# A change to a kernel

A Trainium2 kernel in raw Bass. Each change is traced through the code before it is run; then its result is given, and at the end why.

## The inputs

From the reference program:

~~~python
D_MODEL = 1024
BATCH = 1
SEQ = 512
DEPTH = 4
N_MIXERS = 3
EPS = 1e-6
N_POOL_LAYERS = (DEPTH + 2) // 3
N_GDN_LAYERS = (DEPTH + 1) // 3
N_MLA_LAYERS = DEPTH // 3
POOL_WIDTH = 2 * D_MODEL
POOL_WINDOWS = (2, 4, 8, 16)
POOL_GROUP = POOL_WIDTH // len(POOL_WINDOWS)
GDN_HEADS = 8
GDN_DK = 128
GDN_DV = 256
GDN_CONV = 4
GDN_CHUNK = 64
GDN_QK = GDN_HEADS * GDN_DK
GDN_V = GDN_HEADS * GDN_DV
GDN_CONV_CH = 2 * GDN_QK + GDN_V
GDN_IN = 2 * GDN_QK + 2 * GDN_V + 2 * GDN_HEADS
MLA_HEADS = 16
MLA_NOPE = 128
MLA_ROPE = 64
MLA_V = 128
MLA_Q_LORA = 768
MLA_KV_LORA = 512
MLA_QK = MLA_NOPE + MLA_ROPE
MLA_WIDTH = MLA_HEADS * MLA_V
MLA_IN = MLA_Q_LORA + MLA_KV_LORA + MLA_ROPE + MLA_WIDTH
ROPE_THETA = 10000.0
Q_BLOCK = 128
DEPTH_2 = 2
CHUNK = 64
QBLOCK = 128
MAX_STREAM_OFFSET = 4096
D_SSD = D_MODEL
SSD_HEADDIM = 64
SSD_HEADS = D_SSD // SSD_HEADDIM
SSD_GROUPS = 4
D_STATE = 128
SSD_CONV = 4
SSD_CHUNK = CHUNK
D_CONV = D_MODEL
CONF_KERNEL = 31
DIFF_HEADS = 8
def setup_inputs(seed=0):
    out = dict(first_inputs(seed))
    for name, value in second_inputs(seed + 1).items():
        if name != "x":
            out[name + "_2"] = value
    return out
def setup_inputs(seed=0):
    import zlib
    import numpy as np
    out = dict(_drawn_inputs(seed))
    spreads = {}
    factors = {'pool_scale': 3.197,
     'gdn_norm_g': 4.18,
     'mla_q_norm_g': 8.0,
     'mla_kv_norm_g': 8.0,
     'a_conv_b_2': 2.768,
     'a_d_skip_2': 2.899,
     'a_dw_b_2': 5.383,
     'a_ln_w_2': 4.267,
     'a_ln_b_2': 8.0,
     'c_q_norm_w_2': 5.064,
     'c_k_norm_w_2': 4.475,
     'c_lq1_2': 4.045,
     'c_lk1_2': 7.879,
     'c_lk2_2': 8.0,
     'c_subln_w_2': 3.91}
    for name, (base, spread) in spreads.items():
        noise = np.random.default_rng([zlib.crc32(name.encode()), seed]).standard_normal(out[name].shape)
        drawn = base * np.exp(spread * noise) if base else spread * noise
        out[name] = __import__('jax').numpy.asarray(drawn.astype(out[name].dtype))
    for name, factor in factors.items():
        out[name] = (out[name] * factor).astype(out[name].dtype)
    return out
~~~

## The kernel

This version passes the check below. Parts that the changes do not touch are left out, as marked.

~~~python
import math
from contextlib import ExitStack
import numpy as np
SEQ, D = 512, 1024
P = 128
KD = D // P
EPS = 1e-6
RING = 4
BANKS = 4
SLOT = 1024
DMA_SCRATCH = 1024
LO_PIECE = 256
# ... lines 13 to 25 left out
class Stream:
    def __init__(self, sections):
        self.sec = {}
        slots, banks, tiles, first, next_bank = [0] * RING, [0] * BANKS, 0, 0, 0
# ... lines 30 to 62 left out
        pos, before = s["slot"][j]
# ... lines 64 to 66 left out
    def bank_uses(self, sec, i, j, m):
        s = self.sec[sec]
        b, before, _ = s["tile"][j][m]
        return s["banks0"][b] + before + i * s["per"][1][b]
    def tiles(self, sec, i, j, m):
        s = self.sec[sec]
        _, _, through = s["tile"][j][m]
        return None if through is None else s["tiles0"] + through + i * s["per"][2]
# ... lines 75 to 78 left out
        self.at_start, self.after = [], {x: [] for x in flat}
# ... lines 80 to 99 left out
    def done(self, name):
        self.n += 1
        assert self.counts.setdefault(name, self.n) == self.n, name
        self.counts["per turn"] = max(self.counts.get("per turn", 0), self.n)
        return self.sem, 1
    def of(self, name):
        return self.sem, self.counts.get(name, 1)
    def at(self, name, i=0, ago=0):
        per = self.counts.get("per turn", 1)
        return self.sem, self.counts.get(name, 1) + (i - ago + 1) * per
def program(nc, T, out, counts, layers):
# ... lines 111 to 128 left out
    with top:
# ... lines 130 to 134 left out
        def steps(section, *engines):
            return [Steps(sem(f"{section}_{e}"), counts.setdefault((section, e), {})) for e in engines]
        xT = sb("xT", [P, KD, SEQ])
        xh = sb("xh", [P, KD, SEQ], F32R)
        xl = sb("xl", [P, KD, SEQ], F32R)
# ... lines 140 to 142 left out
        R = sb("R", [P, SEQ])
        Rt = sb("Rt", [P, SEQ])
        sq = sb("sq", [P, 2, SEQ])
        cst = sb("cst", [P, 2 * P])
        ident = cst[:, 0:P]
        ones = cst[:, P:2 * P]
# ... lines 149 to 153 left out
        def wbank(b):
            return psum[:, BANKS + b, :]
# ... lines 156 to 200 left out
        def hi_after(act, sec, i, j, last):
            for nxt in W.ahead(sec, i, j, last):
                slot_hi(act, *nxt)
# ... lines 204 to 212 left out
        def product(pe, sec, i, j, m, hi, lo, waits=None, k0=0, k1=None, between=None):
            q = W.pos(sec, j)
            nk, nm = W.sec[sec]["items"][j]
            b = W.bank(sec, j, m)
            k1 = nk if k1 is None else k1
            if m == k0 == 0:
                pe.wait_ge(lo_ready[q], W.uses(sec, i, j) + 2)
            if k0 == 0:
                pe.wait_ge(bank_taken[b], W.bank_uses(sec, i, j, m) + 1)
            for k in range(k0, k1):
                if waits and waits[k]:
                    pe.wait_ge(*waits[k])
                c = (k * nm + m) * P
                h, l = (hi[k], lo[k]) if isinstance(hi, list) else (hi[:, k, :], lo[:, k, :])
                pe.matmul(gbank(b), whi[:, q, c:c + P], h, start=k == 0, stop=False)
                pe.matmul(gbank(b), whi[:, q, c:c + P], l, start=False, stop=False)
                done = pe.matmul(gbank(b), wlo[:, q, c:c + P], h, start=False, stop=k == nk - 1)
                if k == nk - 1:
                    done.then_inc(*((slot_used[q], 1) if m == nm - 1 else (tile_ready, 1)))
                if between:
                    between(k)
# ... lines 234 to 238 left out
        def tile_taken(sec, i, j, m):
            return bank_taken[W.bank(sec, j, m)], W.bank_uses(sec, i, j, m) + 2
# ... lines 241 to 244 left out
        def loop(eng, n, body, first=False):
# ... lines 246 to 251 left out
        def param(name):
            c0, c1 = PARAMS[name]
            return par[:, c0:c1]
        x_ready = []
        tails = {}
        def load_x(n, j):
# ... lines 258 to 265 left out
                      .then_inc(x_landed[b], 16)
# ... lines 267 to 317 stand in the diff
        def add_tile(dve, sec, i, j, m, t):
            dve.wait_ge(*tile_done(sec, i, j, m))
            dve.tensor_tensor(xT[:, t, :], tile(sec, j, m), xT[:, t, :], ALU.add).then_inc(*taken(sec, j, m))
        def merge(*parts):
            out = {"steps": {}}
            for e in ("sync", "gpsimd", "scalar", "vector", "tensor"):
                fs = [p[e] for p in parts if e in p]
                if fs:
                    out[e] = (lambda fs: lambda eng: [f(eng) for f in fs] and None)(fs)
                ss = [s for p in parts for s in p.get("steps", {}).get(e, [])]
                if ss:
                    out["steps"][e] = ss
            return out
        def pool_layer(n, l):
            nv = norm(n, param(f"norm_g{(0, 3)[l]}"))
            G = D * 2 // 4 // P
# ... lines 334 to 339 left out
            yh = sb(f"pool_yh{n}", [P, 2, G, SEQ], F32R)
            yl = sb(f"pool_yl{n}", [P, 2, G, SEQ], F32R)
# ... lines 342 to 344 left out
            scale = param(f"pool_scale{l}")
            tables_in = sem(f"pool_tables_in{n}")
            ae, ve = steps(f"pool{n}", "scalar", "vector")
            def out_at(g, m):
                return (secs[g + 1], 0, (10 if g < 3 else 0) + m // 2, m % 2)
            def tables(act):
# ... lines 351 to 358 left out
            def scalar(act):
                for g in range(4):
                    ae.turn()
                    for j in range(8):
                        hi_after(act, secs[g], 0, j, True)
                    for m in range(G):
                        act.wait_ge(*tile_taken(secs[g], 0, 4 + m, 0))
                        act.activation(gate[:, m, :], gate[:, m, :], ACT.Silu).then_inc(*ae.done(f"silu {m}"))
# ... lines 367 to 381 stand in the diff
                            nv["first product"](pe, secs[0], 0, 0)
                        else:
                            product(pe, secs[g], 0, j, 0, xh, xl)
# ... lines 385 to 389 left out
            def vector(dve):
# ... lines 391 to 428 left out
                def gated(g, m):
# ... lines 430 to 435 left out
                    dve.wait_ge(*tile_taken(*at))
                    dve.tensor_copy(yh[:, g % 2, m, :], u[:, m, :]).then_inc(*ve.done(f"y hi {m}"))
                    dve.wait_ge(*ve.at(f"y hi {m}", g))
                    dve.tensor_tensor(yl[:, g % 2, m, :], u[:, m, :], yh[:, g % 2, m, :].bitcast(F32), ALU.subtract)\
# ... lines 440 to 448 stand in the diff
                        take_u(g, m)
# ... lines 450 to 459 left out
            x_ready_before = x_ready[-1][-1]
# ... lines 461 to 467 stand in the diff
            before = x_ready[-1][-1]
            def tensor(pe):
                pe.wait_ge(*before)
# ... lines 471 to 495 left out
        def even_layer(n, l):
            S = f"even{n}"
            GROUPS, HG, H, TAPS, EARLY = 4, 4, 16, 31, 13
            PADU = TAPS - 1
            stg = sb("e_stg", [P, 2, 4, SEQ])
# ... lines 501 to 509 left out
            yh = sb("e_yh", [P, 4, SEQ], F32R)
            yl = sb("e_yl", [P, 4, SEQ], F32R)
# ... lines 512 to 530 left out
            sums = gp[:, 0, :, :]
# ... lines 532 to 538 left out
            before = x_ready[-1]
            def glu_at(t, j):
                return 6 * t + j + (t > 1)
            DT = 12
# ... lines 543 to 551 stand in the diff
                return tile_taken(S, 0, j, m)
            def bank(j, m=0):
                return tile(S, j, m)
# ... lines 555 to 558 left out
            def y_rows(i):
                if i == 2:
                    return [y2[:, d, :] for d in range(2)], [y2[:, 2 + d, :] for d in range(2)]
                a = 2 * (i % 2) if i < 2 else 0
                return [yh[:, a + d, :] for d in range(2)], [yl[:, a + d, :] for d in range(2)]
# ... lines 564 to 570 stand in the diff
                        dve.wait_ge(*ve.of(f"summed {m - 2}"))
                    dve.tensor_tensor(sums, a, stg[:, (m - 1) % 2, 0:2, :], ALU.add).then_inc(*ve.done(f"summed {m - 1}"))
            def tail_scalar(act, m):
# ... lines 574 to 593 stand in the diff
                act.wait_ge(*ae.of("ln both"))
                act.activation(Rt[:, :], Rt[:, :], ACT.Exp, scale=-0.5).then_inc(*ae.done("R both"))
                act.wait_ge(*te.of("first norm"))
                act.activation(R[:, :], wbank(0), ACT.Ln, scale=1.0 / (D * EPS), bias=bias[:, 0:1])\
                   .then_inc(*ae.done("ln first"))
                act.wait_ge(*ae.of("ln first"))
                act.activation(R[:, :], R[:, :], ACT.Exp, scale=-0.5).then_inc(*ae.done("R first"))
                for k in range(KD):
# ... lines 602 to 610 stand in the diff
                    if k < KD:
                        dve.scalar_tensor_tensor(out=conv31[:, k, :], in0=xT[:, k, :], scalar=gains[:, k:k + 1],
                                                 in1=Rt[:, :], op0=ALU.mult, op1=ALU.mult).then_inc(*ve.done(f"h {k}"))
                    if k:
                        dve.wait_ge(*ae.of(f"hi {k - 1}"))
                        dve.tensor_tensor(xl[:, k - 1, :], conv31[:, k - 1, :],
                                          xh[:, k - 1, :].bitcast(F32), ALU.subtract).then_inc(*ve.done(f"lo {k - 1}"))
            def residual(dve, k0, k1):
                dve.wait_ge(*ae.of("R first"))
                dve.wait_ge(*ve.of(f"lo {KD - 1}"))
# ... lines 621 to 632 left out
            def tap(dve, c, k):
# ... lines 634 to 637 left out
                if k == 0:
                    dve.wait_ge(*free(glu_at(c // 2, 2 * odd + 1)))
                    if c > 1:
                        dve.wait_ge(*ve.of(f"tap {c - 2} {EARLY - 1}" if odd else f"conv {c - 2}"))
# ... lines 642 to 644 left out
                else:
                    dve.wait_ge(*ve.of(f"tap {c} {k - 1 if odd else k - 2}"))
                    out, old = here, here
                    if k >= (EARLY - 1 if odd else TAPS - 1):
                        out = conv31[:, c, :]
                    if odd and k >= EARLY:
# ... lines 651 to 658 stand in the diff
                a, b = 2 * t, 2 * t + 1
# ... lines 660 to 798 left out
            def conv_silu(act, g, a):
                x = IN_X[a]
                act.wait_ge(*free(in_at(g, a)))
                act.activation(stg[:, g % 2, x, :], stg[:, g % 2, x, :], ACT.Silu,
                               bias=conv[:, 20 * g + 5 * x + 4:20 * g + 5 * x + 5]).then_inc(*ae.done(f"{g} silu {x}"))
# ... lines 804 to 875 left out
            def work_scalar(act, i, between):
# ... lines 877 to 893 left out
                for d in range(2):
                    act.wait_ge(*ve.of(f"{i} y z {d}"))
                    act.activation(ecs[:, d, :], yf[:, d, :], ACT.Square).then_inc(*ae.done(f"{i} y square {d}"))
                act.wait_ge(*te.of(f"{i} y sum 1"))
                act.activation(Rt[:, :], wbank(0), ACT.Ln, scale=1.0 / (2 * P), bias=bias[:, 0:1])\
                   .then_inc(*ae.done(f"{i} ln y"))
                act.wait_ge(*ae.of(f"{i} ln y"))
                act.activation(Rt[:, :], Rt[:, :], ACT.Exp, scale=-0.5).then_inc(*ae.done(f"{i} 1/rms y"))
                between(5)
                hi = y_rows(i)[0]
# ... lines 904 to 910 stand in the diff
                b = i % 2
# ... lines 912 to 914 left out
                for q, dst, name in ((2, xw, "x w"), (0, xd, "x dt")):
                    for h in range(2):
                        dve.wait_ge(*te.of(f"{i} x tokens"))
                        if i and q == 0:
                            dve.wait_ge(*ve.of(f"{i - 1} y lo 1"))
# ... lines 920 to 960 left out
                hi, lo = y_rows(i)
# ... lines 962 to 1014 left out
            def tensor(pe):
# ... lines 1016 to 1032 left out
                for a in range(6):
                    product(pe, S, 0, in_at(0, a), 0, xh, xl)
                def pieces(g):
                    for a in range(6):
                        for k in range(0, KD, 2):
# ... lines 1038 to 1047 stand in the diff
                    for _ in range(count):
                        next(rest, None)
# ... lines 1050 to 1056 left out
                work_tensor(pe, GROUPS - 1, lambda count: fill(rest, count), lambda: ln_var(pe))
# ... lines 1058 to 1067 stand in the diff
                for t in range(GROUPS):
# ... lines 1069 to 1088 left out
                def turn(i):
                    def between(p):
# ... lines 1091 to 1101 stand in the diff
                for i in range(GROUPS - 1):
                    turn(i)
# ... lines 1104 to 1111 stand in the diff
                            for k in (2 * p - 4, 2 * p - 3):
                                ln_hi(act, k)
                    if p == 5:
                        for k in (6, 7):
# ... lines 1116 to 1125 stand in the diff
                small_work = dt_vector(dve)
# ... lines 1127 to 1130 left out
                for _ in small_work:
# ... lines 1132 to 1166 stand in the diff
                        if p > 4:
# ... lines 1168 to 1174 left out
                    if p == 8:
# ... lines 1176 to 1194 stand in the diff
            pre = sb("pre", [P, 4, 3 + SEQ])
            gp = sb("gp", [P, 2, SEQ])
            gs = sb("gs", [P, 2, SEQ])
            stg = sb("stg", [P, 4, SEQ])
# ... lines 1199 to 1210 left out
            NA = sb("NA", [P, 2, NCH, P])
            NB = sb("NB", [P, 2, NCH, P])
            yh = sb("gyh", [P, 2, SEQ], F32R)
            yl = sb("gyl", [P, 2, SEQ], F32R)
# ... lines 1215 to 1221 left out
            S = NA[:, 0, :, :].rearrange("p c n -> p (c n)").rearrange("p (b v) -> p b v", b=2)
# ... lines 1223 to 1512 left out
            def work_vector(dve, i, evac, fill):
# ... lines 1514 to 1612 left out
                for d in range(2):
                    dve.wait_ge(*ve.at(f"y hi {d}", i))
                    dve.tensor_tensor(yl[:, d, :], yf[:, d, :], yh[:, d, :].bitcast(F32), ALU.subtract)\
                       .then_inc(*ve.done(f"y lo {d}"))
            def pieces(pe, s, i):
                for t in range(6):
                    for k in range(KD):
                        product(pe, s, i, t, 0, xh, xl, None, k, k + 1)
                        yield
# ... lines 1622 to 1627 stand in the diff
                    dve.wait_ge(*tile_done(s, i, *at))
                    dve.tensor_tensor(xT[:, m, :], tile(s, *at), xT[:, m, :], ALU.add).then_inc(*taken(s, *at))
# ... lines 1630 to 1649 left out
            def scalar(act):
# ... lines 1651 to 1656 left out
                def turn(i, last):
# ... lines 1658 to 1662 left out
                    for j in (6, 7):
                        hi_after(act, sec, i, j, last)
# ... lines 1665 to 1670 stand in the diff
                for t in range(4):
# ... lines 1672 to 1677 left out
                def turn(i, last):
# ... lines 1679 to 1688 left out
                    for m in range(4, 8):
# ... lines 1690 to 1697 stand in the diff
            def sync(sp):
                for s in (gate_sec, first_sec, sec, last_sec):
                    load_slots(s)(sp)
            def gpsimd(pool):
                for s in (gate_sec, first_sec, sec, last_sec):
                    split_slots(s)(pool)
# ... lines 1704 to 1710 stand in the diff
                dve.tensor_copy(a, pos_i).then_inc(*st.done("pos"))
# ... lines 1712 to 1714 left out
                dve.tensor_scalar(k, a, 1.0 / (2 * math.pi), ROUND, ALU.mult, ALU.add).then_inc(*st.done("turns a"))
# ... lines 1716 to 1729 left out
        def mla_layer(n, l):
            nv = norm(n, param("norm_g2"))
            c_sec, first_sec, sec, last_sec = f"mla_c{n}", f"mla_first{n}", f"mla{n}", f"mla_last{n}"
            PAIRS, CQ, CKV = 8, 6, 4
# ... lines 1734 to 1762 left out
            yh = sb("myh", [P, 2, SEQ], F32R)
            yl = sb("myl", [P, 2, SEQ], F32R)
# ... lines 1765 to 1776 left out
            def c_vector(dve):
# ... lines 1778 to 1786 left out
                def operand(t):
                    q = t >= CKV
                    hi, lo = (qh[:, t - CKV, :], ql[:, t - CKV, :]) if q else (kh[:, t, :], kl[:, t, :])
# ... lines 1790 to 1859 left out
            def in_pieces(pe, s, i, waits=False):
                for t, (j, m) in enumerate(TILES):
                    nk = W.sec[s]["items"][j][0]
                    hi, lo = (kh, kl) if j < 2 else (qh, ql) if j < 5 else (xh, xl)
# ... lines 1864 to 1961 left out
            def work_vector(dve, i, evac):
# ... lines 1963 to 1985 left out
                for hd in range(2):
# ... lines 1987 to 1997 left out
                    dve.tensor_copy(yh[:, hd, :], prob[:, hd, 0:SEQ]).then_inc(*ve.done(f"y hi {hd}"))
                    dve.wait_ge(*ve.at(f"y hi {hd}", i))
                    dve.tensor_tensor(yl[:, hd, :], prob[:, hd, 0:SEQ], yh[:, hd, :].bitcast(F32), ALU.subtract)\
                       .then_inc(*ve.done(f"y lo {hd}"))
                evac(0)
                evac(1)
# ... lines 2004 to 2009 stand in the diff
                    pass
# ... lines 2011 to 2021 left out
            def scalar(act):
# ... lines 2023 to 2031 left out
                def turn(i, last):
# ... lines 2033 to 2037 left out
                    for j in (7, 8):
                        hi_after(act, sec, i, j, last)
# ... lines 2040 to 2045 stand in the diff
                for x in range(2):
                    evac_gate(dve, first_sec, 0, x)
                prep_vector(dve, first_sec, 0, 0)
                def turn(i, last):
                    work_vector(dve, i, lambda x: evac_gate(dve, sec, i, x))
                    prep_vector(dve, sec, i, i + 1)
                    for j in (7, 8):
# ... lines 2053 to 2060 stand in the diff
                act.dma_start(mk[:, :, :], T["mla_masks"].rearrange("p (k n) -> p k n", k=2)).then_inc(pos_in, 16)
            def sync(sp):
                for s in (c_sec, first_sec, sec, last_sec):
                    load_slots(s)(sp)
            def gpsimd(pool):
                for s in (c_sec, first_sec, sec, last_sec):
                    split_slots(s)(pool)
# ... lines 2068 to 2076 stand in the diff
            LAM0 = 0.8 - 0.6 * math.exp(-0.3 * 1)
# ... lines 2078 to 2096 left out
            yh = sb("o_yh", [P, 2, SEQ], F32R)
            yl = sb("o_yl", [P, 2, SEQ], F32R)
# ... lines 2099 to 2390 left out
            def tables(act):
# ... lines 2392 to 2397 left out
            def gpsimd(pool):
                for s in (first_sec, sec, last_sec):
                    split_slots(s)(pool)
# ... lines 2401 to 2407 stand in the diff
        small = []
        small.append((cst[:, :], T["consts"]))
        small.append((par[:, :], T["params"]))
# ... lines 2411 to 2465 left out
SLOTS = {
    "pool": [("pool_g0_", 1, [(8, 1)] * 8 + [(4, 2)] * 2)] +
            [(f"pool_g{g}_", 1, [(8, 1)] * 8 + [(4, 2)] * 6) for g in (1, 2, 3)] + [("pool_g4_", 1, [(4, 2)] * 4)],
    "gdn": [("gdn_ba", 1, [(8, 1)]), ("gdn_first", 1, [(8, 1)] * 6), ("gdn", 7, [(8, 1)] * 6 + [(2, 4)] * 2),
# ... lines 2470 to 2476 stand in the diff
def tiles(w, n=P):
    for c in range(0, w.shape[1], n):
        yield w[:, c:c + n]
def slot_sources(kind, l, A):
# ... lines 2481 to 2522 left out
    if kind == "even":
# ... lines 2524 to 2531 left out
        for g in range(4):
            yield w[:, 2048 + g * 128:2048 + (g + 1) * 128]
# ... lines 2534 to 2542 stand in the diff
            for c in (2048, 1024, 0, 3072):
                yield from tiles(w[:, c + t * 256:c + (t + 1) * 256])
        yield from heads(0)
# ... lines 2546 to 2608 left out
    at, parts = 0, small_parameters(A)
# ... lines 2610 to 2660 left out
~~~

## The check

Each version is built for the chip and then run in the instruction-level simulator with its race detector on. The run must end, and the outputs must be finite and agree with the reference within bounds. A version can fail by a data race, a semaphore race, a deadlock, NaN or inf, wrong values, a read of memory that it has not written, or a refusal by the build. The simulator fills memory that was never written with NaN and refuses most reads of bytes that still belong to an earlier tile.

## Change 1, to the kernel above

~~~diff
--- before.py
+++ after.py
@@ -267,51 +267,87 @@
             def tensor(pe):
                 for k in range(KD):
                     pe.wait_ge(x_landed[k * BLOCKS // KD], 16)
-                    if k >= BANKS:
-                        pe.wait_ge(*ve.at(f"x {k - BANKS}"))
+                    if k >= 3:
+                        pe.wait_ge(*ve.at(f"x {k - 3}"))
                     for t in range(NCH):
-                        last = pe.transpose(wbank(k % BANKS)[:, t * P:(t + 1) * P],
+                        last = pe.transpose(wbank(1 + k % 3)[:, t * P:(t + 1) * P],
                                             xin[:, t, k * P:(k + 1) * P], ident)
                     last.then_inc(*te.done(f"x {k}"))
             def vector(dve):
                 for k in range(KD):
                     dve.wait_ge(*te.at(f"x {k}"))
-                    dve.tensor_copy(xT[:, k, :], wbank(k % BANKS)).then_inc(*ve.done(f"x {k}"))
+                    dve.tensor_copy(xT[:, k, :], wbank(1 + k % 3)).then_inc(*ve.done(f"x {k}"))
             x_ready.append([ve.at(f"x {k}") for k in range(KD)])
             return {"sync": sync, "tensor": tensor, "vector": vector, "steps": {"tensor": [te], "vector": [ve]}}
-        def norm(n, gain):
+        def norm(n, gain, summed=False):
             ae, te, ve = steps(f"norm{n}", "scalar", "tensor", "vector")
-            before = x_ready[-1][-1]
+            before = x_ready[-1]
+            then = []
+            emitted = {"scalar": 0, "vector": 0, "tensor": 0}
+            def tile_scalar(act, m):
+                emitted["scalar"] = m + 1
+                act.wait_ge(*before[m])
+                act.activation(xh[:, m, :], xT[:, m, :], ACT.Copy, scale=gain[:, m:m + 1]).then_inc(*ae.done(f"hi {m}"))
+                if m >= 2:
+                    act.wait_ge(*(ve.of(f"summed {max(1, m - 2)}") if summed else te.of(f"sum {m - 2}")))
+                act.activation(sq[:, m % 2, :], xT[:, m, :], ACT.Square).then_inc(*ae.done(f"square {m}"))
+            def lo(dve, k):
+                dve.wait_ge(*before[k])
+                dve.wait_ge(*ae.of(f"hi {k}"))
+                dve.scalar_tensor_tensor(out=xl[:, k, :], in0=xT[:, k, :], scalar=gain[:, k:k + 1],
+                                         in1=xh[:, k, :].bitcast(F32), op0=ALU.mult, op1=ALU.subtract)\
+                   .then_inc(*ve.done(f"lo {k}"))
+            def tile_vector(dve, m):
+                emitted["vector"] = m + 1
+                if m:
+                    lo(dve, m - 1)
+                if summed and m >= 2:
+                    dve.wait_ge(*ae.of(f"square {m - 1}"))
+                    if m > 2:
+                        dve.wait_ge(*ve.of(f"summed {m - 2}"))
+                    dve.tensor_tensor(Rt[:, :], sq[:, 0, :] if m == 2 else Rt[:, :], sq[:, (m - 1) % 2, :], ALU.add)\
+                       .then_inc(*ve.done(f"summed {m - 1}"))
+            def sum_squares(pe, k):
+                emitted["tensor"] = k + 1
+                pe.wait_ge(*ae.of(f"square {k}"))
+                pe.matmul(wbank(0), ones, sq[:, k % 2, :], start=k == 0, stop=k == KD - 1).then_inc(*te.done(f"sum {k}"))
+            def tile_tensor(pe, m):
+                if not summed and m >= 3:
+                    sum_squares(pe, m - 3)
             def scalar(act):
-                act.wait_ge(*before)
-                for k in range(KD):
-                    if k >= 2:
-                        act.wait_ge(*te.at(f"sum {k - 2}"))
-                    act.activation(sq[:, k % 2, :], xT[:, k, :], ACT.Square).then_inc(*ae.done(f"square {k}"))
-                act.wait_ge(*te.at(f"sum {KD - 1}"))
+                for m in range(emitted["scalar"], KD):
+                    tile_scalar(act, m)
+                for load in then:
+                    load(act)
+                act.wait_ge(*te.of(f"sum {KD - 1}"))
                 act.activation(Rt[:, :], wbank(0), ACT.Ln, bias=bias[:, 0:1], scale=1.0 / D)\
                    .then_inc(*ae.done("ln"))
-                act.wait_ge(*ae.at("ln"))
+                act.wait_ge(*ae.of("ln"))
                 act.activation(R[:, :], Rt[:, :], ACT.Exp, scale=-0.5).then_inc(*ae.done("R"))
-            def sum_squares(pe, k):
-                pe.wait_ge(*ae.at(f"square {k}"))
-                pe.matmul(wbank(0), ones, sq[:, k % 2, :], start=k == 0, stop=k == KD - 1)\
-                  .then_inc(*te.done(f"sum {k}"))
             def first_product(pe, sec, i, j):
-                product(pe, sec, i, j, 0, xh, xl, [ve.at(f"lo {k}") for k in range(KD)],
-                        between=lambda k: sum_squares(pe, k))
+                first = emitted["tensor"]
+                def between(k):
+                    if not summed and k >= first:
+                        sum_squares(pe, k)
+                for k in range(KD):
+                    product(pe, sec, i, j, 0, xh, xl, [ve.of(f"lo {k}") for k in range(KD)], k, k + 1)
+                    between(k)
+                if summed:
+                    pe.wait_ge(*ve.of(f"summed {KD - 2}"))
+                    pe.matmul(wbank(0), ones, Rt[:, :], start=True, stop=False)
+                    pe.wait_ge(*ae.of(f"square {KD - 1}"))
+                    pe.matmul(wbank(0), ones, sq[:, (KD - 1) % 2, :], start=False, stop=True)\
+                      .then_inc(*te.done(f"sum {KD - 1}"))
             def vector(dve):
-                dve.wait_ge(*before)
-                for k in range(KD):
-                    dve.tensor_scalar(xh[:, k, :], xT[:, k, :], gain[:, k:k + 1], None, ALU.mult)\
-                       .then_inc(*ve.done(f"hi {k}"))
-                    dve.wait_ge(*ve.at(f"hi {k}"))
-                    dve.scalar_tensor_tensor(out=xl[:, k, :], in0=xT[:, k, :], scalar=gain[:, k:k + 1],
-                                             in1=xh[:, k, :].bitcast(F32), op0=ALU.mult, op1=ALU.subtract)\
-                       .then_inc(*ve.done(f"lo {k}"))
-                dve.wait_ge(*ae.at("R"))
-            return {"scalar": scalar, "vector": vector, "steps": {"scalar": [ae], "tensor": [te], "vector": [ve]},
-                    "first product": first_product}
+                for m in range(emitted["vector"], KD):
+                    tile_vector(dve, m)
+                lo(dve, KD - 1)
+                dve.wait_ge(*ae.of("R"))
+            tails[n] = {"scalar": tile_scalar, "vector": tile_vector, "tensor": tile_tensor}
+            return {"scalar": scalar, "vector": vector, "first product": first_product, "then": then}
+        def behind(engine, eng, n, m):
+            if n + 1 in tails:
+                tails[n + 1][engine](eng, m)
         def add_to_x(dve, sec, i, j, tiles):
             for m, t in enumerate(tiles):
                 add_tile(dve, sec, i, j, m, t)
@@ -367,15 +403,16 @@
                     for j in range(8, len(W.sec[secs[g]]["items"])):
                         hi_after(act, secs[g], 0, j, True)
                 for j in range(4):
+                    for m in (2 * j, 2 * j + 1):
+                        behind("scalar", act, n, m)
                     hi_after(act, secs[4], 0, j, True)
-                    for m in (2 * j, 2 * j + 1):
-                        if n + 1 in tails:
-                            tails[n + 1]["scalar"](act, m)
             def tensor(pe):
                 def out_products(g):
                     for m in range(KD):
                         product(pe, *out_at(g, m), yh[:, g % 2], yl[:, g % 2],
                                 [ve.at(f"y lo {k}", g) for k in range(G)])
+                        if g == 3:
+                            behind("tensor", pe, n, m)
                 for g in range(4):
                     for j in range(8):
                         if g == j == 0:
@@ -440,9 +477,9 @@
                        .then_inc(*ve.done(f"y lo {m}"))
                 def add_out(g):
                     for m in range(KD):
+                        if g == 3:
+                            behind("vector", dve, n, m)
                         add_tile(dve, *out_at(g, m), m)
-                        if g == 3 and n + 1 in tails:
-                            tails[n + 1]["vector"](dve, m)
                 for g in range(4):
                     ve.turn()
                     for m in range(G):
@@ -461,7 +498,8 @@
             x_ready.append([tile_taken(*out_at(3, m)) for m in range(KD)])
             me = {"sync": sync, "gpsimd": gpsimd, "scalar": scalar, "tensor": tensor, "vector": vector,
                   "steps": {"scalar": [ae], "vector": [ve]}}
-            return merge({"scalar": tables}, nv, me)
+            nv["then"].append(tables)
+            return merge(nv, me)
         def store_x(n, l):
             y = sb("y", [P, 2, D])
             te, ve = steps("store_x", "tensor", "vector")
@@ -543,9 +581,9 @@
             def in_at(g, x):
                 return 25 + 6 * g + x
             IN_X = (2, 3, 0, 1)
-            def out_at(first, m):
-                return (S, 0, first + m // 2, m % 2)
-            OUT01, OUTB, OUT23 = 49, 53, 61
+            def out3_at(m):
+                return (S, 0, OUT3 + m // 4, m % 4)
+            OUTA, OUT3, OUTB = 49, 57, 59
             def done(j, m=0):
                 return tile_done(S, 0, j, m)
             def free(j, m=0):
@@ -564,7 +602,7 @@
             def tail_vector(dve, m):
                 if m == 0:
                     dve.tensor_tensor(gains[:, :], g1, g2, ALU.mult).then_inc(*ve.done("gains"))
-                if m >= 2:
+                if 2 <= m < KD - 1:
                     dve.wait_ge(*ae.of(f"squares {m - 1}"))
                     a = stg[:, 0, 0:2, :] if m == 2 else sums
                     if m > 2:
@@ -574,20 +612,28 @@
                 act.wait_ge(*before[m])
                 if m >= 2:
                     act.wait_ge(*ve.of(f"summed {max(1, m - 2)}"))
-                act.activation(stg[:, m % 2, 0, :], xT[:, m, :], ACT.Square, scale=math.sqrt(EPS))\
-                   .then_inc(*ae.done(f"scaled {m}"))
+                if m < KD - 1:
+                    act.activation(stg[:, m % 2, 0, :], xT[:, m, :], ACT.Square, scale=math.sqrt(EPS))\
+                       .then_inc(*ae.done(f"scaled {m}"))
                 act.activation(stg[:, m % 2, 1, :], xT[:, m, :], ACT.Square, scale=g1[:, m:m + 1])\
                    .then_inc(*ae.done(f"squares {m}"))
+            def tail_tensor(pe, m):
+                if m == KD - 2:
+                    pe.wait_ge(*ve.of(f"summed {KD - 3}"))
+                    pe.matmul(wbank(1), ones, sums[:, 0, :], start=True, stop=False)
+                    pe.matmul(wbank(1), ones, sums[:, 1, :], start=False, stop=False)
             def sums_tensor(pe):
-                last = KD - 1
-                pe.wait_ge(*ve.of(f"summed {last - 1}"))
-                pe.matmul(wbank(1), ones, sums[:, 0, :], start=True, stop=False)
-                pe.matmul(wbank(1), ones, sums[:, 1, :], start=False, stop=False)
+                b = (KD - 2) % 2
+                pe.wait_ge(*ae.of(f"squares {KD - 2}"))
+                for q in range(2):
+                    pe.matmul(wbank(1), ones, stg[:, b, q, :], start=False, stop=False)
+                pe.wait_ge(*ae.of(f"squares {KD - 1}"))
+                pe.matmul(wbank(1), ones, stg[:, 1 - b, 1, :], start=False, stop=False)
+                pe.wait_ge(*ve.of("scaled last"))
+                pe.matmul(wbank(1), ones, stg[:, 1 - b, 0, :], start=False, stop=True).then_inc(*te.done("both norms"))
                 pe.matmul(wbank(0), ones, sums[:, 0, :], start=True, stop=False)
-                pe.wait_ge(*ae.of(f"squares {last}"))
-                pe.matmul(wbank(1), ones, stg[:, last % 2, 0, :], start=False, stop=False)
-                pe.matmul(wbank(1), ones, stg[:, last % 2, 1, :], start=False, stop=True).then_inc(*te.done("both norms"))
-                pe.matmul(wbank(0), ones, stg[:, last % 2, 0, :], start=False, stop=True).then_inc(*te.done("first norm"))
+                pe.matmul(wbank(0), ones, stg[:, b, 0, :], start=False, stop=False)
+                pe.matmul(wbank(0), ones, stg[:, 1 - b, 0, :], start=False, stop=True).then_inc(*te.done("first norm"))
             def norms_scalar(act):
                 act.wait_ge(*te.of("both norms"))
                 act.activation(Rt[:, :], wbank(1), ACT.Ln, scale=1.0 / D, bias=bias[:, 4:5]).then_inc(*ae.done("ln both"))
@@ -602,9 +648,12 @@
                     act.wait_ge(*ve.of(f"h {k}"))
                     act.activation(xh[:, k, :], conv31[:, k, :], ACT.Copy).then_inc(*ae.done(f"hi {k}"))
             def norms_vector(dve):
+                dve.wait_ge(*before[KD - 1])
+                dve.wait_ge(*ve.of(f"summed {KD - 3}"))
+                dve.scalar_tensor_tensor(out=stg[:, (KD - 1) % 2, 0, :], in0=xT[:, KD - 1, :], scalar=EPS,
+                                         in1=xT[:, KD - 1, :], op0=ALU.mult, op1=ALU.mult).then_inc(*ve.done("scaled last"))
                 dve.memset(ue[:, :, 0:PADU], 0.0).then_inc(*ve.done("pads of ue"))
                 dve.memset(uk[:, :, 0:PADU], 0.0).then_inc(*ve.done("pads of uk"))
-                dve.wait_ge(*before[KD - 1])
                 dve.wait_ge(*ve.of("pads of uk"))
                 dve.wait_ge(*ae.of("R both"))
                 for k in range(KD + 1):
@@ -651,8 +700,9 @@
                         old = conv31[:, c, :]
                     dve.scalar_tensor_tensor(out=out, in0=src[:, k:k + SEQ], scalar=w, in1=old, op0=ALU.mult,
                                              op1=ALU.add).then_inc(*ve.done(f"tap {c} {k}"))
-            def late_taps(dve, a, k0, k1):
-                for k in range(k0, k1):
+            def late_taps(dve, q0, q1):
+                for q in range(q0, q1):
+                    a, k = 1 + 4 * (q // (TAPS - EARLY)), EARLY + q % (TAPS - EARLY)
                     tap(dve, a, k)
                     tap(dve, a + 2, k)
             def glu_vector(dve, t, other):
@@ -904,7 +954,7 @@
                 for d in range(2):
                     act.wait_ge(*ve.of(f"{i} y {d}"))
                     if i == 3:
-                        act.wait_ge(*done(OUT01 + 3, 1))
+                        act.wait_ge(*done(OUTA + KD - 1))
                     act.activation(hi[d], yf[:, d, :], ACT.Copy).then_inc(*ae.done(f"{i} y hi {d}"))
             def work_vector(dve, i, between):
                 csc = slice(4 * i, 4 * i + 4)
@@ -1038,10 +1088,11 @@
                             product(pe, S, 0, in_at(g, a), 0, xh, xl, None, k, k + 2)
                             yield
                 def end_pieces():
-                    hi, lo = [yh[:, k, :] for k in range(4)], [yl[:, k, :] for k in range(4)]
+                    hi = [yh[:, k, :] for k in range(4)] + y_rows(2)[0]
+                    lo = [yl[:, k, :] for k in range(4)] + y_rows(2)[1]
                     for m in range(KD):
-                        for k in (0, 2):
-                            product(pe, *out_at(OUT01, m), hi, lo, [ve.of(f"{k // 2} y lo {k % 2}") for k in range(4)],
+                        for k in (0, 2, 4):
+                            product(pe, S, 0, OUTA + m, 0, hi, lo, [ve.of(f"{k // 2} y lo {k % 2}") for k in range(6)],
                                     k, k + 2)
                             yield
                 def fill(rest, count):
@@ -1058,10 +1109,10 @@
                 for _ in rest:
                     pass
                 for m in range(KD):
+                    product(pe, *out3_at(m), *y_rows(3), [ve.of(f"3 y lo {k}") for k in range(2)])
+                for m in range(KD):
                     product(pe, S, 0, OUTB + m, 0, xh, xl, [ve.of(f"yb lo {k}") for k in range(KD)])
-                hi, lo = y_rows(2)[0] + y_rows(3)[0], y_rows(2)[1] + y_rows(3)[1]
-                for m in range(KD):
-                    product(pe, *out_at(OUT23, m), hi, lo, [ve.of(f"{2 + k // 2} y lo {k % 2}") for k in range(4)])
+                    behind("tensor", pe, n, m)
             def scalar(act):
                 act.dma_start(mU[:, :], T["gdn_masks"][:, 0:P]).then_inc(mask_in, 16)
                 norms_scalar(act)
@@ -1091,11 +1142,12 @@
                         if 1 <= p <= 4:
                             hi_after(act, S, 0, in_at(i + 1, p - 1), True)
                             first_tap(act, i + 1, p - 1)
+                        if p == 4:
+                            for a in range(4):
+                                conv_silu(act, i + 1, a)
                         if p == 5:
                             hi_after(act, S, 0, in_at(i + 1, 4), True)
                     work_scalar(act, i, between)
-                    for a in range(4):
-                        conv_silu(act, i + 1, a)
                     z_silu(act, i + 1, 0)
                     hi_after(act, S, 0, in_at(i + 1, 5), True)
                     z_silu(act, i + 1, 1)
@@ -1104,8 +1156,9 @@
                 def last_between(p):
                     if p == 0:
                         ln_scalar(act, 1)
+                    for m in {1: (0, 1), 2: (2,), 3: (3, 4), 4: (5,), 5: (6,)}.get(p, ()):
+                        hi_after(act, S, 0, OUTA + m, True)
                     if 1 <= p <= 4:
-                        hi_after(act, S, 0, OUT01 + p - 1, True)
                         for k in (2 * p - 2, 2 * p - 1):
                             ln_silu(act, k)
                         if p > 1:
@@ -1116,10 +1169,12 @@
                             ln_hi(act, k)
                 ln_scalar(act, 0)
                 work_scalar(act, GROUPS - 1, last_between)
+                hi_after(act, S, 0, OUTA + 7, True)
+                for m in range(2):
+                    hi_after(act, S, 0, OUT3 + m, True)
                 for m in range(KD):
+                    behind("scalar", act, n, m)
                     hi_after(act, S, 0, OUTB + m, True)
-                for m in range(4):
-                    hi_after(act, S, 0, OUT23 + m, True)
             def vector(dve):
                 norms_vector(dve)
                 residual(dve, 0, 3)
@@ -1132,35 +1187,28 @@
                     pass
                 for a in range(4):
                     other_taps(dve, 0, a)
-                    late_taps(dve, 1, EARLY + 5 * a, min(EARLY + 5 * a + 5, TAPS))
                 def turn(i):
-                    k = EARLY + 6 * i
                     def between(p):
-                        if p == 1:
-                            late_taps(dve, 5, k, k + 1)
                         if 3 <= p <= 6:
                             other_taps(dve, i + 1, p - 3)
-                            late_taps(dve, 5, k + p - 2, k + p - 1)
-                        if p == 7:
-                            late_taps(dve, 5, k + 5, k + 6)
+                        first, count = {0: (0, 1), 1: (1, 1), 2: (2, 1), 3: (3, 1), 4: (4, 2), 5: (6, 1), 6: (7, 2),
+                                        7: (9, 3)}.get(p, (0, 0))
+                        late_taps(dve, 12 * i + first, 12 * i + first + count)
                     work_vector(dve, i, between)
                 for i in range(GROUPS - 1):
                     turn(i)
-                def add(first, m):
-                    add_tile(dve, *out_at(first, m), m)
                 def last_between(p):
                     if p == 0:
                         for k in range(KD):
                             ln_centered(dve, k)
                     if p == 2:
-                        add(OUT01, 0)
-                        add(OUT01, 1)
+                        for m in range(2):
+                            add_tile(dve, S, 0, OUTA + m, 0, m)
                     if 3 <= p <= 6:
                         ln_normed(dve, 2 * p - 6)
                         ln_normed(dve, 2 * p - 5)
-                        if p < 6:
-                            add(OUT01, 2 * p - 4)
-                            add(OUT01, 2 * p - 3)
+                        for m in {3: (2, 3), 4: (4,), 5: (5,), 6: (6,)}[p]:
+                            add_tile(dve, S, 0, OUTA + m, 0, m)
                         if p > 3:
                             ln_y(dve, 2 * p - 8)
                             ln_y(dve, 2 * p - 7)
@@ -1176,19 +1224,21 @@
                         for k in (6, 7):
                             ln_lo(dve, k)
                 work_vector(dve, GROUPS - 1, last_between)
+                add_tile(dve, S, 0, OUTA + 7, 0, 7)
                 for m in range(KD):
+                    add_tile(dve, *out3_at(m), m)
+                for m in range(KD):
+                    behind("vector", dve, n, m)
                     add_tile(dve, S, 0, OUTB + m, 0, m)
-                for m in range(KD):
-                    add(OUT23, m)
             def sync(sp):
                 load_slots(S)(sp)
             def gpsimd(pool):
                 split_slots(S)(pool)
-            tails[n] = {"scalar": tail_scalar, "vector": tail_vector}
-            x_ready.append([tile_taken(*out_at(OUT23, m)) for m in range(KD)])
+            tails[n] = {"scalar": tail_scalar, "vector": tail_vector, "tensor": tail_tensor}
+            x_ready.append([tile_taken(S, 0, OUTB + m, 0) for m in range(KD)])
             return {"sync": sync, "gpsimd": gpsimd, "scalar": scalar, "tensor": tensor, "vector": vector}
         def gdn_layer(n, l):
-            nv = norm(n, param("norm_g1"))
+            nv = norm(n, param("norm_g1"), True)
             gate_sec, first_sec, sec, last_sec = f"gdn_ba{n}", f"gdn_first{n}", f"gdn{n}", f"gdn_last{n}"
             H, DK = 8, 128
             DV = 256
@@ -1622,6 +1672,8 @@
             def out_tensor(pe, s, i, h, j):
                 for m in range(KD):
                     product(pe, s, i, j + m // 4, m % 4, yh, yl, [ve.at(f"y lo {k}", h) for k in range(2)])
+                    if s == last_sec:
+                        behind("tensor", pe, n, m)
             def adds_of(dve, s, i, j):
                 def add(m):
                     at = (j + m // 4, m % 4)
@@ -1665,6 +1717,8 @@
                 loop(act, H - 1, turn)
                 work_scalar(act, H - 1, lambda k: None)
                 for j in (0, 1):
+                    for m in range(4 * j, 4 * j + 4):
+                        behind("scalar", act, n, m)
                     hi_after(act, last_sec, 0, j, True)
             def vector(dve):
                 gate_vector(dve)
@@ -1690,8 +1744,9 @@
                         add(m)
                 loop(dve, H - 1, turn)
                 work_vector(dve, H - 1, lambda t: None, lambda: None)
-                for j in (0, 1):
-                    add_to_x(dve, last_sec, 0, j, range(4 * j, 4 * j + 4))
+                for m in range(KD):
+                    behind("vector", dve, n, m)
+                    add_tile(dve, last_sec, 0, m // 4, m % 4, m)
             def tables(act):
                 act.wait_ge(*x_ready_before)
                 act.dma_start(masks[:, :, :], T["gdn_masks"].rearrange("p (k n) -> p k n", k=6)).then_inc(masks_in, 16)
@@ -1704,7 +1759,8 @@
             x_ready.append([tile_taken(last_sec, 0, m // 4, m % 4) for m in range(KD)])
             me = {"sync": sync, "gpsimd": gpsimd, "scalar": scalar, "tensor": tensor, "vector": vector,
                   "steps": {"scalar": [ab, ap_, ae], "tensor": [tb, tp, te], "vector": [vbs, vp, ve]}}
-            return merge({"scalar": tables}, nv, me)
+            nv["then"].append(tables)
+            return merge(nv, me)
         def rotary_tables(dve, act, st, sa, which, pos_i, cosT, sinT, tmp, inv, engine):
             a, k, m = tmp
             if engine == "vector":
@@ -2004,6 +2060,8 @@
             def out_tensor(pe, s, i, h, j):
                 for m in range(KD):
                     product(pe, s, i, j + m // 4, m % 4, yh, yl, [ve.at(f"y lo {k}", h) for k in range(2)])
+                    if s == last_sec:
+                        behind("tensor", pe, n, m)
             def tensor(pe):
                 c_tensor(pe)
                 for _ in in_pieces(pe, first_sec, 0, True):
@@ -2040,6 +2098,8 @@
                 loop(act, PAIRS - 1, turn)
                 work_scalar(act, PAIRS - 1, lambda t: None, lambda j: None)
                 for j in (0, 1):
+                    for m in range(4 * j, 4 * j + 4):
+                        behind("scalar", act, n, m)
                     hi_after(act, last_sec, 0, j, True)
             def vector(dve):
                 c_vector(dve)
@@ -2053,8 +2113,9 @@
                         add_to_x(dve, sec, i, j, range(4 * (j - 7), 4 * (j - 7) + 4))
                 loop(dve, PAIRS - 1, turn)
                 work_vector(dve, PAIRS - 1, lambda x: None)
-                for j in (0, 1):
-                    add_to_x(dve, last_sec, 0, j, range(4 * j, 4 * j + 4))
+                for m in range(KD):
+                    behind("vector", dve, n, m)
+                    add_tile(dve, last_sec, 0, m // 4, m % 4, m)
             def tables(act):
                 act.wait_ge(*x_ready_before)
                 act.dma_start(pos_i, T["positions"].to_broadcast([P, SEQ])).then_inc(pos_in, 16)
@@ -2068,9 +2129,10 @@
             x_ready.append([tile_taken(last_sec, 0, m // 4, m % 4) for m in range(KD)])
             me = {"sync": sync, "gpsimd": gpsimd, "scalar": scalar, "tensor": tensor, "vector": vector,
                   "steps": {"scalar": [ab, ap_, ae], "tensor": [tb, tp, te], "vector": [vbs, vp, ve]}}
-            return merge({"scalar": tables}, nv, me)
+            nv["then"].append(tables)
+            return merge(nv, me)
         def odd_layer(n, l):
-            nv = norm(n, param("c_norm_w"))
+            nv = norm(n, param("c_norm_w"), True)
             first_sec, sec, last_sec = f"odd_first{n}", f"odd{n}", f"odd_last{n}"
             PAIRS = 4
             SCALE = 64 ** -0.5
@@ -2401,7 +2463,8 @@
             x_ready.append([tile_taken(last_sec, 0, m // 4, m % 4) for m in range(KD)])
             me = {"sync": sync, "gpsimd": gpsimd, "scalar": scalar, "tensor": tensor, "vector": vector,
                   "steps": {"scalar": [ab, ap_, ae], "tensor": [tb, tp, te], "vector": [vbs, vp, ve]}}
-            return merge({"scalar": tables}, nv, me)
+            nv["then"].append(tables)
+            return merge(nv, me)
         STAGE = {"load": load_x, "pool": pool_layer, "gdn": gdn_layer, "mla": mla_layer, "even": even_layer,
                  "odd": odd_layer, "store": store_x}
         stages = []
@@ -2470,7 +2533,7 @@
             ("gdn_last", 1, [(2, 4)] * 2)],
     "mla": [("mla_c", 1, [(8, 1)] * 11), ("mla_first", 1, MLA_IN), ("mla", 7, MLA_IN + [(2, 4)] * 2),
             ("mla_last", 1, [(2, 4)] * 2)],
-    "even": [("even", 1, [(8, 1)] * 49 + [(4, 2)] * 4 + [(8, 1)] * 8 + [(4, 2)] * 4)],
+    "even": [("even", 1, [(8, 1)] * 49 + [(6, 1)] * 8 + [(2, 4)] * 2 + [(8, 1)] * 8)],
     "odd": [("odd_first", 1, [(8, 1)] * 8), ("odd", 3, [(8, 1)] * 7 + [(2, 4)] * 2 + [(8, 1)]),
             ("odd_last", 1, [(2, 4)] * 2)],
 }
@@ -2534,9 +2597,9 @@
             yield w[:, 2560 + g * 128:2560 + (g + 1) * 128]
             yield from tiles(w[:, 1024 + g * 256:1024 + (g + 1) * 256])
             yield from tiles(w[:, g * 256:(g + 1) * 256])
-        yield from tiles(out[0:512], 256)
+        yield from tiles(out[0:768])
+        yield from tiles(out[768:1024], 512)
         yield from tiles(out[1024:2048])
-        yield from tiles(out[512:1024], 256)
     if kind == "odd":
         w, out = A["c_w_in_2"][l], A["c_w_out_2"][l]
         def heads(t):
~~~

### Trace

1. The diff, hunk by hunk.
- load_x: transposes move to `wbank(1 + k % 3)`, freed after 3.
- norm: split into `tile_scalar` / `tile_vector` / `tile_tensor`, registered in `tails[n]`. ScalarE writes `xh`, VectorE writes `xl`; the `summed` form adds squares into `Rt`. `behind` emits layer n+1's piece inside layer n.
- pool: `behind` around the g == 3 outputs; `tables` moves into `then`.
- even: outputs become OUTA (49, eight of `(6, 1)`), OUT3 (57, two of `(2, 4)`) and OUTB (59, eight of `(8, 1)`). `tail_tensor` and "scaled last" are new, and late taps and `conv_silu` move. `x_ready` becomes the OUTB tiles.
- gdn, mla: `behind` in `out_tensor`, scalar and vector at `last_sec`.
- gdn and odd norms take `summed=True`. SLOTS and slot_sources follow.

2. load_x. For k=0,1,2 the banks are 1,2,3; k=3 returns to bank 1 and waits `ve.at("x 0")`, the copy out of that bank; k=7 uses bank 2 and waits x 4, which also used bank 2. This matches the modulus.

3. Slots of even. 49 + 8 + 2 + 8 = 67 items. A `(6, 1)` item holds 6*128 = 768 columns and `(2, 4)` holds 1024; SLOT is 1024. Sources: `tiles(out[0:768])` gives 8, `tiles(out[768:1024], 512)` gives 2, `tiles(out[1024:2048])` gives 8. The order is that of 49, 57, 59. The contraction of OUTA has six rows of y: `yh` 0..3 plus `y_rows(2)`, six names in the wait list. It agrees.

4. y rows reused. `y_rows(3)` is `yh[:, 2..3]`, which OUTA reads as group 1. ScalarE waits `done(OUTA + KD - 1)` before writing hi for i == 3, and PE completes matmuls in order, so all OUTA reads are past. The lo follows the hi. Does this wait hang? OUTA+7 needs the bank of OUTA+3, added at p == 3, ahead of the final y. The exact `fill` counts are left out, but `for _ in rest` finishes the pieces without needing y 3.

5. Unsummed norm in a tail (mla after gdn, pool after mla). PE emits sum m-3 after product m: m=3 gives sum 0, m=7 gives sum 4. `first` is then 5, and `between` emits 5, 6, 7. ScalarE square 3 waits sum 1, emitted after product 4; product 4 needs the bank of add 0; DVE reaches add 0 at once. Square 7 waits sum 5, which needs lo 0..5 and square 5, all ahead of it. No cycle appears.

6. Summed norm. Squares 0 and 1 go to `sq[0]`, `sq[1]`; `summed 1` at m=2 reads both; square 2 and square 3 wait it; square 4 waits `summed 2`, which read `sq[:, 0]`. The last is `summed 6` at m=7, then PE adds `Rt` and `sq[:, 1]` of square 7. Values total eight squares. "ln" overwrites `Rt` only after `sum 7`. Closed.

7. The even layer's own tail behind pool. `summed 5` is issued at m=6 on DVE before add 6, and `tail_tensor` m=6 waits it after product 6. "scaled last" writes `stg[:, 1, 0]`, whose older content (scaled 5) was consumed by `summed 5`, which is waited. Squares 6 sits in `stg[:, 0]`, squares 7 in `stg[:, 1, 1]`. Bank 1 has one start and one stop. Sound.

8. Now `xh` and `xl` as targets of a tail. `tile_scalar` does `act.wait_ge(*before[m])` and then writes `xh[:, m, :]`. Is every earlier PE read of that tile finished? In pool, the readers of `xh` are the input products, which PE issues before the outputs of g == 3; a taken output m proves those reads complete. In gdn and mla, the `last_sec` outputs read `yh`, `yl`, so the same reasoning closes it.

9. In even the last outputs are different: `product(pe, S, 0, OUTB + m, 0, xh, xl, [ve.of(f"yb lo {k}") ...])`. Each of the eight products reads `xh[:, 0..7, :]` and `xl[:, 0..7, :]`. The new order is OUT3, then OUTB, and `x_ready` holds `tile_taken(S, 0, OUTB + m, 0)`. The layer behind even, odd, now registers a norm in `tails`, since `norm` ends with `tails[n] = ...`. The stage list is left out, but the second program has DEPTH_2 = 2 and the stages `even` and `odd`; the odd norm's `summed` tail is what even's `behind` calls can reach.

10. First trip. ScalarE runs `behind("scalar", act, n, 0)`: it waits for add OUTB+0 to be taken, then writes `xh[:, 0, :]` with odd's gain times x. Add OUTB+0 proves only product OUTB+0 done. PE goes on with OUTB+1, whose k=0 step reads `h = hi[:, 0, :]` of the same `xh`, under waits on `yb lo`, its slot and its bank. None of these waits looks at odd's `hi 0`, and `hi 0` waits on nothing from product 1. Nothing orders the pair.

11. Middle trip. DVE runs `behind("vector", dve, n, 1)`: lo 0 writes `xl[:, 0, :]` before add OUTB+1. Products 1, 2, 3 may read `xl[:, 0]` at any moment around that, because their banks need no add of tile 0 or later. With four banks, product 5 reuses the bank freed by add 1, so it starts after lo 0 and certainly reads odd's `xh[:, 0]`, `xl[:, 0]` in place of yb.

12. Could some other wait hold ScalarE back? Odd's square 0 and square 1 wait nothing more; `hi_after(act, S, 0, OUTB + m)` comes after each tile and cannot protect tile 0. Could even own a separate `xh`? `norms_scalar` writes `xh[:, k, :]`, and the layer's input products use `xh, xl`, the names made once in `program`; the part of even's allocations that is printed creates `e_yh` and `e_yl` only. The old order ended on OUT23, which read y rows, and odd had no tail; both protections left with this change.

13. Forecast. The overwrite of `xh[:, 0]` and `xl[:, 0]` under products OUTB+1 to OUTB+3 is an unordered write and read of SBUF, present on every schedule. Wrong values, from product 5 on at the latest, would follow as well, but the race detector should meet the unordered pair first. The build and the earlier layers show no fault on the printed lines.

Verdict before the run: it fails with a data race (chance of passing: 5 in 100).

### Result

The version failed with a data race.

~~~text
RaceCondition: Single-core race (core 0)
WRITE(xh) without proper synchronization with prior op READ(xh) which is PE instruction #9299, but this WRITE is only synchronized with PE instructions through #9296.
Prior Instruction I-17383 :  PE Matmult out=[dt.float32@psum_set+1536:[[4096, 128], [1, 512]]] in=[dt.float32r@xh_set:[[4096, 128], [1, 512]], dt.float32r@wlo_set:[[4096, 128], [1, 128]]] start_tensor_calc=False stop_tensor_calc=False tile_size=(128, 128) tile_position=(0, 0) 
Current Instruction I-3962 : ACT Activation wait:S[bank_taken2]>=118 out=[dt.float32r@xh_set:[[4096, 128], [1, 512]]] in=[dt.float32@xT_set:[[4096, 128], [1, 512]], 0, dt.float32@par_set+213:[[639, 128], [1, 1]], 0] func=ActivationFunctionType.Copy  update:S[norm6_scalar]++1
~~~

## Trying a fix

Step 10 found it. `norm6_scalar` is odd's `hi 0`, released by `bank_taken2>=118` for OUTB+0, covering PE #9296; #9299 is OUTB+1's k=0 `wlo` matmul on `xh`, in bank 3. Ending on OUT3, which reads only y rows, also covers step 11's `xl`.

~~~diff
--- before.py
+++ after.py
@@ -584,5 +584,5 @@
             def out3_at(m):
                 return (S, 0, OUT3 + m // 4, m % 4)
-            OUTA, OUT3, OUTB = 49, 57, 59
+            OUTA, OUTB, OUT3 = 49, 57, 65
             def done(j, m=0):
                 return tile_done(S, 0, j, m)
@@ -1110,7 +1110,7 @@
                     pass
                 for m in range(KD):
+                    product(pe, S, 0, OUTB + m, 0, xh, xl, [ve.of(f"yb lo {k}") for k in range(KD)])
+                for m in range(KD):
                     product(pe, *out3_at(m), *y_rows(3), [ve.of(f"3 y lo {k}") for k in range(2)])
-                for m in range(KD):
-                    product(pe, S, 0, OUTB + m, 0, xh, xl, [ve.of(f"yb lo {k}") for k in range(KD)])
                     behind("tensor", pe, n, m)
             def scalar(act):
@@ -1171,9 +1171,10 @@
                 work_scalar(act, GROUPS - 1, last_between)
                 hi_after(act, S, 0, OUTA + 7, True)
-                for m in range(2):
-                    hi_after(act, S, 0, OUT3 + m, True)
                 for m in range(KD):
-                    behind("scalar", act, n, m)
                     hi_after(act, S, 0, OUTB + m, True)
+                for j in range(2):
+                    for m in range(4 * j, 4 * j + 4):
+                        behind("scalar", act, n, m)
+                    hi_after(act, S, 0, OUT3 + j, True)
             def vector(dve):
                 norms_vector(dve)
@@ -1227,8 +1228,8 @@
                 add_tile(dve, S, 0, OUTA + 7, 0, 7)
                 for m in range(KD):
-                    add_tile(dve, *out3_at(m), m)
+                    add_tile(dve, S, 0, OUTB + m, 0, m)
                 for m in range(KD):
                     behind("vector", dve, n, m)
-                    add_tile(dve, S, 0, OUTB + m, 0, m)
+                    add_tile(dve, *out3_at(m), m)
             def sync(sp):
                 load_slots(S)(sp)
@@ -1236,5 +1237,5 @@
                 split_slots(S)(pool)
             tails[n] = {"scalar": tail_scalar, "vector": tail_vector, "tensor": tail_tensor}
-            x_ready.append([tile_taken(S, 0, OUTB + m, 0) for m in range(KD)])
+            x_ready.append([tile_taken(*out3_at(m)) for m in range(KD)])
             return {"sync": sync, "gpsimd": gpsimd, "scalar": scalar, "tensor": tensor, "vector": vector}
         def gdn_layer(n, l):
@@ -2534,5 +2535,5 @@
     "mla": [("mla_c", 1, [(8, 1)] * 11), ("mla_first", 1, MLA_IN), ("mla", 7, MLA_IN + [(2, 4)] * 2),
             ("mla_last", 1, [(2, 4)] * 2)],
-    "even": [("even", 1, [(8, 1)] * 49 + [(6, 1)] * 8 + [(2, 4)] * 2 + [(8, 1)] * 8)],
+    "even": [("even", 1, [(8, 1)] * 49 + [(6, 1)] * 8 + [(8, 1)] * 8 + [(2, 4)] * 2)],
     "odd": [("odd_first", 1, [(8, 1)] * 8), ("odd", 3, [(8, 1)] * 7 + [(2, 4)] * 2 + [(8, 1)]),
             ("odd_last", 1, [(2, 4)] * 2)],
@@ -2599,6 +2600,6 @@
             yield from tiles(w[:, g * 256:(g + 1) * 256])
         yield from tiles(out[0:768])
+        yield from tiles(out[1024:2048])
         yield from tiles(out[768:1024], 512)
-        yield from tiles(out[1024:2048])
     if kind == "odd":
         w, out = A["c_w_in_2"][l], A["c_w_out_2"][l]
~~~

A taken OUT3 tile follows every OUTB product in PE order, so odd's `hi` and `lo` no longer meet a reader of `xh` or `xl`. SLOTS, sources, indices and all three engine orders move together: 49 + 8 + 8 + 2 items remain 67. Four-tile tails before each slot release match gdn and mla. The main risk is a second fault in the left-out fill schedule or odd's preparation, hidden by the first stop. Chance of passing: 84 in 100.

The patched version passed the check.

The run confirms that the reordered outputs pass, but a chip was not tried. The patch cures the fault: the last products no longer read what odd's tail writes. It keeps the tails and gives up their overlap with OUTB; they now run behind OUT3, whose products take two k steps instead of eight. The hunks passed together, so none is proven alone. The printed lines show no second place to mend.

## Why change 1 failed

The rule is from the code: a taken tile, by its own `tile_done` wait, vouches for PE work only up to its own product. Before the change OUT23 came last and `norm` registered no tail. The Trainium skill's TensorE page says that matmuls complete in program order, so a taken OUT3 tile covers the earlier OUTB reads.

A chip is harmed too: ScalarE and TensorE run independently, and OUTB+5 starts behind odd's `lo 0` and reads odd's rows (not run).

The trace in hindsight. Steps 10 and 12 decided it.

Step 4 is false: "`y_rows(3)` is `yh[:, 2..3]`, which OUTA reads as group 1". For i=3, `a` is 0, so the rows are `yh[:, 0..1]`, group 0's. OUTA reads 0..3, so the conclusion stands.

Step 13 stops short: "under products OUTB+1 to OUTB+3". OUTB+4 waits for add OUTB+0, which precedes `lo 0`, so it is unordered as well.

Steps 9 and 12 rested on left-out lines: the stage list and even's allocations. `norm6` and `xh` in the message settle both. Step 12's "creates `e_yh` and `e_yl` only" is false in a detail: the printed allocations of even also create `e_stg`. That is not an `xh`, so the conclusion stands. Step 4's `fill` counts were also left out; the patched version's pass shows that its wait does not hang there.

The wrong values of steps 11 and 13 are absent from the patched version, where OUTB is finished first.

To carry over. When the next layer's first writes are moved behind the current layer's last outputs, check that those outputs do not read the buffer being written, or that each write waits for the last output that reads the bytes it overwrites: a wait that product m was taken by itself says nothing of product m+1's reads.
